# A change to a kernel

A Trainium2 kernel in Tile. Each change is traced through the code before it is run; then its result is given, and at the end why.

## The inputs

From the reference program:

~~~python
D_MODEL = 2048
BATCH = 1
SEQ = 256
DEPTH = 1
GRID_W = 64
CTX_LEN = 256
HEAD_DIM = 128
N_Q_HEADS = 16
N_KV_HEADS = 4
Q_PER_KV = N_Q_HEADS // N_KV_HEADS
WINDOW = 128
BLOCK = 128
ROPE_THETA = 10000.0
GLA_HEADS = 4
GLA_DK = D_MODEL // 2 // GLA_HEADS
GLA_DV = D_MODEL // GLA_HEADS
GLA_LOWRANK = 16
GLA_GATE_NORM = 16.0
GLA_CHUNK = 64
D_FF = 5632
CONV_W = 3
EPS = 1e-6
ATTN_WIDTH = N_Q_HEADS * HEAD_DIM
KV_WIDTH = N_KV_HEADS * HEAD_DIM
GLA_K_WIDTH = GLA_HEADS * GLA_DK
GLA_V_WIDTH = GLA_HEADS * GLA_DV
IN_SPLITS = (ATTN_WIDTH, KV_WIDTH, KV_WIDTH, GLA_K_WIDTH, GLA_K_WIDTH, GLA_V_WIDTH, GLA_V_WIDTH,
             GLA_LOWRANK, GLA_LOWRANK, D_MODEL, D_MODEL)
IN_WIDTH = sum(IN_SPLITS)
kernel_name = "hybrid_swa_gla_convffn_prefix_dit"
_drawn_inputs = setup_inputs
def setup_inputs(seed: int = 0) -> dict:
    key = jax.random.key(seed)
    ks = jax.random.split(key, 24)
    D, L = D_MODEL, DEPTH
    def nrm(k, shape, s):
        return jax.random.normal(k, shape, jnp.float32) * s
    return {
        "x": nrm(ks[0], (BATCH, SEQ, D), 1.0),
        "c": nrm(ks[1], (BATCH, D), 1.0),
        "ctx": nrm(ks[2], (BATCH, CTX_LEN, D), 1.0),
        "c_ctx": nrm(ks[3], (D,), 1.0),
        "w_mod": nrm(ks[4], (L, D, 6 * D), 0.5 * D ** -0.5),
        "b_mod": nrm(ks[5], (L, 6 * D), 0.02),
        "g_mix": 1.0 + nrm(ks[6], (L, D), 0.05),
        "w_in": nrm(ks[7], (L, D, IN_WIDTH), D ** -0.5),
        "q_norm": 1.0 + nrm(ks[8], (L, HEAD_DIM), 0.05),
        "k_norm": 1.0 + nrm(ks[9], (L, HEAD_DIM), 0.05),
        "attn_sink": nrm(ks[10], (L, N_Q_HEADS), 0.5),
        "w_gate_f": nrm(ks[11], (L, GLA_LOWRANK, GLA_K_WIDTH), GLA_LOWRANK ** -0.5),
        "b_gate_f": nrm(ks[12], (L, GLA_K_WIDTH), 0.1),
        "w_gate_b": nrm(ks[13], (L, GLA_LOWRANK, GLA_K_WIDTH), GLA_LOWRANK ** -0.5),
        "b_gate_b": nrm(ks[14], (L, GLA_K_WIDTH), 0.1),
        "gla_norm": 1.0 + nrm(ks[15], (L, GLA_DV), 0.05),
        "w_attn_o": nrm(ks[16], (L, ATTN_WIDTH, D), ATTN_WIDTH ** -0.5),
        "w_gla_o": nrm(ks[17], (L, GLA_V_WIDTH, D), GLA_V_WIDTH ** -0.5),
        "w_out": nrm(ks[18], (L, D, D), D ** -0.5),
        "g_ffn": 1.0 + nrm(ks[19], (L, D), 0.05),
        "w_up": nrm(ks[20], (L, D, 2 * D_FF), D ** -0.5),
        "conv_w": nrm(ks[21], (L, CONV_W, 2 * D_FF), CONV_W ** -0.5),
        "conv_b": nrm(ks[22], (L, 2 * D_FF), 0.02),
        "w_down": nrm(ks[23], (L, D_FF, D), D_FF ** -0.5),
    }
def setup_inputs(seed=0):
    import zlib
    import numpy as np
    out = dict(_drawn_inputs(seed))
    spreads = {}
    factors = {'b_mod': 2.771,
     'g_mix': 4.929,
     'q_norm': 8.0,
     'k_norm': 8.0,
     'attn_sink': 8.0,
     'w_gate_f': 3.885,
     'b_gate_f': 8.0,
     'w_gate_b': 4.315,
     'b_gate_b': 8.0,
     'gla_norm': 8.0,
     'g_ffn': 3.663,
     'conv_b': 8.0}
    for name, (base, spread) in spreads.items():
        noise = np.random.default_rng([zlib.crc32(name.encode()), seed]).standard_normal(out[name].shape)
        drawn = base * np.exp(spread * noise) if base else spread * noise
        out[name] = __import__('jax').numpy.asarray(drawn.astype(out[name].dtype))
    for name, factor in factors.items():
        out[name] = (out[name] * factor).astype(out[name].dtype)
    return out
~~~

## The kernel

This version passes the check below. Parts that the changes do not touch are left out, as marked.

~~~python
from contextlib import ExitStack
import numpy as np
import concourse.bass as bass
import concourse.tile as tile
from concourse import mybir
F32 = mybir.dt.float32
F32R = mybir.dt.float32r
U8 = mybir.dt.uint8
AF = mybir.ActivationFunctionType
ALU = mybir.AluOpType
AX = mybir.AxisListType
PSUM = bass.MemoryType.PSUM
P = 128
D = 2048
T = 256
KT = D // P
HD = 128
GRID_W = 64
EPS = 1e-6
NEG = -3.0e38
QA, KA, VA, QB, KB, VB, RB = 0, 2048, 2560, 3072, 4096, 5120, 7168
LR, GA, GB = 9216, 9248, 11296
DFF = 5632
SCALE = HD ** -0.5
def layer_kernel(ctx, tc, A, out):
    nc = tc.nc
    V, S, G, PE = nc.vector, nc.scalar, nc.gpsimd, nc.tensor
    pool = lambda *a, **k: ctx.enter_context(tc.tile_pool(*a, **k))
    cst = pool(name="cst", bufs=1)
    big = pool(name="big", bufs=16)
    wr = pool(name="wr", bufs=7)
    wh = pool(name="wh", bufs=3)
    f2 = pool(name="f2", bufs=1)
    sm = pool(name="sm", bufs=4)
    dram = pool(name="dram", bufs=1, space=bass.MemoryType.DRAM)
    acc = pool(name="acc", bufs=4, space=PSUM)
    ps = pool(name="ps", bufs=1, space=PSUM)
    w_in = A["w_in"][0]
    w_mod = A["w_mod"][0]
    F2_BUFS = {"fa": 4, "fb": 4, "fc": 6}
    def M(name, shape, dt=F32):
        return big.tile(shape, dt, name=name, tag="M")
    def W2(tag, name, shape, dt=F32):
        return f2.tile(shape, dt, name=name, tag=tag, bufs=F2_BUFS[tag])
    def bank(name, shape=(P, 512), side=False):
        return ps.tile(list(shape), F32, name=name, tag="side" if side else "main", bufs=3 if side else 1)
    def split(hi, lo, src):
        S.activation(hi, src, AF.Copy)
        return V.tensor_tensor(lo, src, hi.bitcast(F32), op=ALU.subtract).ins
    def in_order(*ins):
        for a, b in zip(ins, ins[1:]):
            tc.add_manual_dep(b, a.name, mybir.DependencyInfo(
                mybir.DependencyClass.NoSync, mybir.DependencyReason.DATA), reason="order")
    last, pin = [None], [None]
    opening = []
    def pe_seq(i):
        if opening and opening[0] is not i.ins:
            in_order(opening[0], i.ins)
            opening[:] = [i.ins]
        return i
    def mm(*a, **k):
        r = pe_seq(PE.matmul(*a, **k))
        last[0] = r.ins
        return r
    def after(i):
        if pin[0] is not None:
            tc.add_manual_dep(i.ins, pin[0].name, mybir.DependencyInfo(
                mybir.DependencyClass.NoSync, mybir.DependencyReason.DATA), reason="place among the products")
        return i
    def mm_b(*a, **k):
        return pe_seq(after(PE.matmul(*a, **k)))
    def turn_b(*a):
        return pe_seq(after(PE.transpose(*a)))
    chain = [None]
    def load(dst, src):
        d = nc.sync.dma_start(dst, src).ins
        if chain and chain[-1] is None:
            chain[:] = [d]
        elif chain:
            tc.add_manual_dep(d, chain[-1].name, mybir.DependencyInfo(
                mybir.DependencyClass.NoSync, mybir.DependencyReason.DATA), reason="order of loads")
            chain[:] = [d]
        return d
    ident = cst.tile([P, P], F32, name="ident")
    load(ident, A["k_ident"])
    x00 = M("x00", [P, D])
    load(x00, A["x"][0][0:P, :])
    crow = sm.tile([32, P], F32, name="crow", tag="t128", bufs=2)
    nc.scalar.dma_start(crow[0:16, :], A["c"][0].rearrange("(k p) -> k p", p=P))
    nc.scalar.dma_start(crow[16:32, :], A["c_ctx"].rearrange("(k p) -> k p", p=P))
    sel = cst.tile([P, 34], F32, name="sel")
    G.dma_start(sel, A["k_sel"])
    ones = cst.tile([P, P], F32, name="ones")
    V.memset(ones, 1.0)
    silu_c = S.activation(crow, crow, AF.Silu)
    with tc.issue_after(silu_c.ins):
        S.preload_act_table_set("natural_log_exp_and_others")
    cS = W2("fb", "cS", [P, KT, 32])
    V.memset(cS, 0.0)
    csd = dram.tile([KT, P], F32, name="csd")
    G.dma_start(csd, crow[0:16, :])
    pt = bank("pc0", (P, 32))
    PE.transpose(pt, crow, ident[:32, :32])
    for i in range(2):
        V.tensor_copy(cS[:, :, i], pt[:, 16 * i:16 * i + 16])
    def columns(name, parts, eng=G, put=None):
        rows = sm.tile([P, P], F32, name="rows", tag="t128", bufs=2)
        n = 0
        for ap in parts:
            k = ap.shape[0] // P
            eng.dma_start(rows[n:n + k, :], ap.rearrange("(k p) -> k p", p=P))
            n += k
        t = cst.tile([P, n], F32, name=name)
        def turn():
            pt = bank("pt_" + name, (P, P))
            turn_b(pt[:, :n], rows[:n, :], ident[:n, :n])
            V.tensor_copy(t, pt[:, :n])
        if put is None:
            turn()
        else:
            put(turn)
        return t
    turn_c1 = []
    c1 = columns("c1", [A["b_mod"][0], A["g_mix"][0], A["g_ffn"][0]], put=turn_c1.append)
    bmod, gmix, gffn = c1[:, 0:96], c1[:, 96:112], c1[:, 112:128]
    bg_steps = []
# ... lines 127 to 129 left out
    def defer(n, fn):
        later.append([n, fn])
    def flush():
        while later:
            later.pop(0)[1]()
    def aside():
        if beside:
            beside[2] += beside[1]
            while beside[2] >= 1.0:
                beside[2] -= 1.0
                next(beside[0], None)
    def midway():
        if beside:
            pin[0] = last[0]
            aside()
            pin[0] = None
    def tick():
# ... lines 147 to 154 left out
        bg_rate[1] += bg_rate[0]
        while bg_rate[1] >= 1.0 and bg_steps:
            bg_rate[1] -= 1.0
            bg_steps.pop(0)()
        pin[0] = None
    def wload(src):
        n = src.shape[0] // P
        raw = wr.tile([P, 2, 512], F32, name="raw", tag="raw")
        load(raw[:, 0:n, :], src.rearrange("(c p) d -> p c d", p=P))
        return raw
    hold, last_lo = [], [None]
    early, hold_hi = [], []
    def wsplit(src):
        if early and isinstance(early[0], tuple):
            return early.pop(0)
        return wsplit_raw(early.pop(0) if early else wload(src), src.shape[0] // P)
    def wsplit_raw(raw, n=2):
        with tc.high_priority():
            hi = wh.tile([P, 2, 512], F32R, name="whi", tag="whi")
            lo = wh.tile([P, 2, 512], F32R, name="wlo", tag="wlo")
            j = S.activation(hi[:, 0:n, :], raw[:, 0:n, :], AF.Copy).ins
            i = V.tensor_tensor(lo[:, 0:n, :], raw[:, 0:n, :], hi[:, 0:n, :].bitcast(F32), op=ALU.subtract).ins
            before = hold.pop(0) if hold else None
            if before is not None:
                in_order(before, i)
            before = hold_hi.pop(0) if hold_hi else None
            if before is not None:
                in_order(before, j)
            last_lo[0] = i
        return hi, lo
    def proj_nat(w, r0, c0, kts, lhs, evac, by_tile=False, mid=None):
        banks = [acc.tile([P, 512], F32, name="acc", tag="acc") for _ in lhs]
        mms = []
        for k0 in kts[::2]:
            tick()
            nk = min(2, kts[-1] + 1 - k0)
            hi, lo = wsplit(w[r0 + k0 * P:r0 + (k0 + nk) * P, c0:c0 + 512])
            def part0(i):
                for k in range(nk):
                    kt = k0 + k
                    ahi, alo = lhs[i](kt)
                    mm(banks[i], ahi, hi[:, k, :], start=(kt == kts[0]), stop=False)
                    mms.append(mm(banks[i], alo, hi[:, k, :], start=False, stop=False).ins)
            def part1(i):
                for k in range(nk):
                    kt = k0 + k
                    mms.append(mm(banks[i], lhs[i](kt)[0], lo[:, k, :], start=False,
                                         stop=(kt == kts[-1])).ins)
            if by_tile and k0 + nk > kts[-1]:
                for i in range(len(lhs)):
                    part0(i)
                    part1(i)
                    if i:
                        in_order(end, mms[-4])
                    end = mms[-1]
            else:
                for part in (part0, part1):
                    for i in range(len(lhs)):
                        part(i)
                    if part is part0:
                        (mid or midway)()
        for i in range(len(lhs)):
            evac(i, banks[i])
    def proj_T(w, c0, kts, rhs, evac, mid=None):
        n = len(rhs)
        per = 2 // n
        banks = [acc.tile([P, 512], F32, name="acc", tag="acc") for _ in range(4 // per)]
        for k0 in kts[::2]:
            tick()
            nk = min(2, kts[-1] + 1 - k0)
            hi, lo = wsplit(w[k0 * P:(k0 + nk) * P, c0:c0 + 512])
            for part in range(2):
                if part:
                    (mid or midway)()
                for f in range(4):
                    for k in range(nk):
                        kt = k0 + k
                        w_ = (lo if part else hi)[:, k, f * P:(f + 1) * P]
                        for i, r in enumerate(rhs):
                            b = (f % per) if n == 1 else i
                            o = banks[f // per][:, b * T:(b + 1) * T]
                            ahi, alo = r(kt)
                            mm(o, w_, ahi, start=(kt == kts[0] and b == 0 and part == 0),
                                      stop=(kt == kts[-1] and part == 1), skip_group_check=True)
                            if part == 0:
                                mm(o, w_, alo, start=False, stop=False, skip_group_check=True)
        for i in range(len(banks)):
            evac(i, banks[i])
    def proj_pair(w, c0, kts, pair, banks, evac):
        for k0 in kts[::2]:
            tick()
            nk = min(2, kts[-1] + 1 - k0)
            hi, lo = wsplit(w[k0 * P:(k0 + nk) * P, c0:c0 + 512])
            for f in range(4):
                for k in range(nk):
                    mm(banks[f], hi[:, k, f * P:(f + 1) * P], pair(k0 + k),
                                  start=(k0 + k == kts[0]), stop=False, skip_group_check=True)
            for f in range(4):
                for k in range(nk):
                    mm(banks[f][:, 0:T], lo[:, k, f * P:(f + 1) * P], pair(k0 + k)[:, 0, :],
                              start=False, stop=(k0 + k == kts[-1]), skip_group_check=True)
        for f in range(4):
            evac(f, banks[f])
    ALL = list(range(KT))
    def mod_both(part, t0, n, dst, put=None):
        a = []
        c0, w = part * D + t0 * P, n * P
        nk = 16 // n
        def step(k0):
            if k0 == 0:
                a.append(bank(f"pm{part}_{t0}", (P, w), side=True))
            raw = M("mraw", [P, nk, w])
            load(raw, w_mod[k0 * P:(k0 + nk) * P, c0:c0 + w].rearrange("(c p) d -> p c d", p=P))
            for k in range(nk):
                kt = k0 + k
                q = 32 * (kt % 4)
                mm_b(a[0][q:q + 32, :], cS[:, kt, :], raw[:, k, :], start=(kt < 4), stop=(kt >= 12))
            if k0 == KT - nk:
                tr = W2("fb", "mtr", [P, n, 4, 32])
                V.transpose(tr.rearrange("p a b c -> p (a b c)"), a[0])
                a.append(tr)
                if put is not None:
                    put(end)
        def end():
            pc = bank(f"pcol{part}_{t0}", (32, n * 4, 2))
            mm_b(pc, sel[:, 0:32], a[1].rearrange("p a b c -> p (a b) c")[:, :, 0:2], start=True, stop=True)
            pv = pc.rearrange("p (a b) c -> p b c a", b=4)
            for b4 in range(4):
                V.tensor_copy(dst[32 * b4:32 * b4 + 32, :, t0:t0 + n], pv[:, b4, :, :])
            b0 = part * 16 + t0
            d = dst[:, :, t0:t0 + n]
            V.tensor_tensor(d, d, bmod[:, b0:b0 + n].unsqueeze(1).to_broadcast([P, 2, n]), op=ALU.add)
        steps = [lambda k0=k0: step(k0) for k0 in range(0, KT, nk)]
        return steps if put is not None else steps + [end]
    def mod_latent(parts, begin=None):
        seq = [(part, dst, h, j) for h in range(2) for part, dst in parts for j in range(KT)]
        raws, row = {}, []
        def get(i):
            if 0 <= i < len(seq) and i not in raws:
                part, _, h, j = seq[i]
                raws[i] = wr.tile([P, 2, 512], F32, name="raw", tag="raw").rearrange("p a b -> p (a b)")
                load(raws[i], A["w_modT"][part - 2, h, j])
        def half(h):
            row[:] = [f2.tile([P, 1024], F32, name="csrow", tag="mod", bufs=1)]
            load(row[0], csd[8 * h:8 * h + 8, :].rearrange("k p -> (k p)").partition_broadcast(P))
        def step(i):
            part, dst, h, j = seq[i]
            get(i)
            get(i + 1)
            d = dst[:, j:j + 1]
            b0 = part * 16 + j
            i0 = V.tensor_tensor_reduce(out=raws[i], in0=raws[i], in1=row[0], scale=1.0,
                                        scalar=d if h else bmod[:, b0:b0 + 1],
                                        op0=ALU.mult, op1=ALU.add, accum_out=d).ins
            if begin is not None and i == 0:
                in_order(begin, i0)
            in_order(last_lo[0], i0)
        n = len(seq) // 2
        idle_ = lambda: None
        return ([lambda: half(0), idle_] + [lambda i=i: step(i) for i in range(n)]
                + [lambda: half(1), idle_] + [lambda i=i: step(i) for i in range(n, 2 * n)])
    def rows_from_cols(name, col):
        pt = bank("pt_" + name, (KT, P), side=True)
        turn_b(pt, col, ident)
        row = sm.tile([KT, P], F32, name="row", tag="t128", bufs=2)
        S.activation(row, pt, AF.Copy)
        d = dram.tile([KT, P], F32, name="d" + name)
        G.dma_start(d, row)
        r = M(name, [P, D])
        G.dma_start(r, d.rearrange("k p -> (k p)").partition_broadcast(P))
        return r
    shift1 = cst.tile([P, 2, KT], F32, name="shift1")
    scale1 = cst.tile([P, 2, KT], F32, name="scale1")
    shift2 = cst.tile([P, KT], F32, name="shift2")
    scale2 = cst.tile([P, KT], F32, name="scale2")
    gcol1 = cst.tile([P, KT], F32, name="gcol1")
    gcol2 = cst.tile([P, KT], F32, name="gcol2")
    def rms_scale(ss, n, shape):
        v = sm.tile(shape, F32, name="msq", tag="msq")
        r = sm.tile(shape, F32, name="rstd", tag="rstd")
        t = sm.tile(shape, F32, name="newt", tag="newt")
        V.tensor_scalar(v, ss, 1.0 / n, EPS, op0=ALU.mult, op1=ALU.add)
        S.activation(r, v, AF.Ln)
        S.activation(r, r, AF.Exp, scale=-0.5)
        V.tensor_tensor(t, r, r, op=ALU.mult)
        V.tensor_tensor(t, t, v, op=ALU.mult)
        V.tensor_scalar(t, t, -0.5, 1.5, op0=ALU.mult, op1=ALU.add)
        V.tensor_tensor(r, r, t, op=ALU.mult)
        return r
    groups = [(0, 2), (2, 2), (4, 4), (8, 4), (12, 4)]
    mods = [[mod_both(part, t0, n, dst, put) for part, dst in ((1, scale1), (0, shift1))]
            for (t0, n), put in zip(groups, [None, None] + 3 * [lambda fn: defer(0, fn)])]
    xr = [M(f"xr{i}", [P, 8, T]) for i in range(4)]
    rrow1 = []
    kbt = M("kb0", [P, 4, 512])
    vb0 = M("vb0", [P, 4, 512])
    def load_tokens(s):
        x = []
        for t in range(2):
            x_ = x00
            if s or t:
                x_ = M(f"x{s}{t}", [P, D])
                load(x_, A["ctx" if s else "x"][0][t * P:(t + 1) * P, :])
            x.append(x_)
        return x
    def square(eng, x_, t, ss):
        junk = (kbt, vb0)[t].rearrange("p a b -> p (a b)")
        if eng is S:
            return S.activation(junk, x_, AF.Square, accum_out=ss[:, t:t + 1]).ins
        return V.scalar_tensor_tensor(junk, x_, 1.0, x_, op0=ALU.mult, op1=ALU.mult,
                                      accum_out=ss[:, t:t + 1]).ins
    def turn_tokens(s, t, x_):
        for g in range(4):
            pt = bank("ptx", (P, 4, P), side=True)
            for k in range(4):
                kt = g * 4 + k
                i = PE.transpose(pt[:, k, :], x_[:, kt * P:(kt + 1) * P], ident)
                if not s + t + kt:
                    opening[:] = [i.ins]
                pe_seq(i)
            dst = xr[2 * s + g // 2][:, (g % 2) * 4:(g % 2) * 4 + 4, t * P:(t + 1) * P]
            if g % 2:
                i = V.tensor_copy(dst, pt).ins
            else:
                S.activation(dst, pt, AF.Copy)
        return i
    def factors(ss):
        cols = rms_scale(ss, D, [P, 2])
        dgs = [sm.tile([P, P], F32, name="dg", tag="t128", bufs=2) for _ in range(2)]
        for t in range(2):
            V.tensor_scalar(dgs[t], ident, cols[:, t:t + 1], None, op0=ALU.mult)
        return dgs
    def factor_row(s, dgs):
        pr = bank("pr", (P, T), side=True)
        for t in range(2):
            pe_seq(PE.matmul(pr[:, t * P:(t + 1) * P], ones[:, 0:P], dgs[t], start=True, stop=True))
        r = W2("fa", f"rrow{s}", [P, T])
        S.activation(r, pr, AF.Copy)
        rrow1.append(r)
    def h_tok(s, t):
        return lambda kt: (hh[s][kt // 8][:, kt % 8, t * P:(t + 1) * P],
                           hl[s][kt // 8][:, kt % 8, t * P:(t + 1) * P])
    def h_all(s):
        return lambda kt: (hh[s][kt // 8][:, kt % 8, :], hl[s][kt // 8][:, kt % 8, :])
    h_x = [h_tok(0, 0), h_tok(0, 1)]
    h_xc = h_x + [h_tok(1, 0), h_tok(1, 1)]
    def affine_split(hi, lo, xk, row, scale, shift):
        a = V.scalar_tensor_tensor(xk, xk, scale, row, op0=ALU.mult, op1=ALU.mult)
        S.activation(hi, xk, AF.Identity, bias=shift)
        b = V.scalar_tensor_tensor(lo, xk, shift, hi.bitcast(F32), op0=ALU.add, op1=ALU.subtract)
        return a.ins, b.ins
    def affine_scale(s, t0, n):
        sc = scale1[:, s, t0:t0 + n]
        V.scalar_tensor_tensor(sc, sc, 1.0, gmix[:, t0:t0 + n], op0=ALU.add, op1=ALU.mult)
        for kt in range(t0, t0 + n):
            xk = xr[2 * s + kt // 8][:, kt % 8, :]
            V.scalar_tensor_tensor(xk, xk, scale1[:, s, kt:kt + 1], rrow1[s], op0=ALU.mult, op1=ALU.mult)
    def affine_shift(s, t0, n):
        for kt in range(t0, t0 + n):
            xk = xr[2 * s + kt // 8][:, kt % 8, :]
            sh = shift1[:, s, kt:kt + 1]
            hi, lo = hh[s][kt // 8][:, kt % 8, :], hl[s][kt // 8][:, kt % 8, :]
            j = S.activation(hi, xk, AF.Identity, bias=sh).ins
            i = V.scalar_tensor_tensor(lo, xk, sh, hi.bitcast(F32), op0=ALU.add, op1=ALU.subtract).ins
        return i, j
    def add_to(dst, first):
        def evac(i, b):
            if first:
                S.activation(dst(i), b, AF.Copy)
            else:
                V.tensor_tensor(dst(i), dst(i), b, op=ALU.add)
        return evac
    hh, hl = [[], []], [[], []]
    def more_h(half):
        for s in range(2):
            hh[s].append(M(f"h{s}{half}hi", [P, 8, T], F32R))
            hl[s].append(M(f"h{s}{half}lo", [P, 8, T], F32R))
    warm = acc.tile([P, 512], F32, name="warm", tag="acc")
    def idle(n):
        for _ in range(n):
            pe_seq(PE.transpose(warm[:, 0:P], ident, ident))
    x_t = load_tokens(0)
    sums = [sm.tile([P, 2], F32, name="ss0", tag="ss0", bufs=2) for _ in range(2)]
    square(S, x_t[0], 0, sums[0])
    i = turn_tokens(0, 0, x_t[0])
    in_order(i, square(V, x_t[1], 1, sums[0]))
    turn_tokens(0, 1, x_t[1])
    turn_c1[0]()
    (a0, a1, ea), (b0, b1, eb) = mods[0]
    a0()
    dgs = factors(sums[0])
    a1()
    factor_row(0, dgs)
    idle(8)
    ea()
    b0()
    affine_scale(0, *groups[0])
    idle(12)
    b1()
    idle(6)
    eb()
    idle(14)
    more_h(0)
    qb0 = [W2("fc", "qb0", [P, 512]) for _ in range(4)]
    kts = ALL[0:2]
    early.extend(wload(w_in[0:2 * P, QB + j * 512:QB + j * 512 + 512]) for j in range(2))
    x_t = load_tokens(1)
    raws = [wload(w_in[0:2 * P, c:c + 512]) for c in (KB, VB)]
    i, j = affine_shift(0, *groups[0])
    hold.append(i)
    hold_hi.extend([None, j])
    proj_T(w_in, QB, kts, [h_all(0)], add_to(lambda i: qb0[i], True))
    sq0 = square(S, x_t[0], 0, sums[1])
    sq1 = square(V, x_t[1], 1, sums[1])
    proj_T(w_in, QB + 512, kts, [h_all(0)], add_to(lambda i: qb0[2 + i], True))
    in_order(last_lo[0], sq1)
    hold_hi.append(sq0)
    hold.append(sq1)
    early.append(wsplit_raw(raws[0]))
    dgs = factors(sums[1])
    for t in range(2):
        turn_tokens(1, t, x_t[t])
    early.append(wsplit_raw(raws[1]))
    (a0, a1, ea), (b0, b1, eb) = mods[1]
    a0()
    factor_row(1, dgs)
    a1()
    affine_scale(1, *groups[0])
    affine_shift(1, *groups[0])
    def mid_k():
        ea()
        b0()
        for s in range(2):
            affine_scale(s, *groups[1])
    def mid_v():
        eb()
        hi.append(affine_shift(0, *groups[1])[1])
    def evac_v(i, b):
        if i < 2:
            V.tensor_copy(vb0[:, i, :], b)
        else:
            in_order(hi[0], S.activation(vb0[:, i, :], b, AF.Copy).ins)
    hi = []
    proj_T(w_in, KB, kts, [h_all(0), h_all(1)], add_to(lambda i: kbt[:, i, :], True), mid=mid_k)
    b1()
    early.extend(wload(w_in[2 * P:4 * P, c:c + 512]) for c in (QB, QB + 512, KB, VB))
    proj_nat(w_in, 0, VB, kts, h_xc, evac_v, mid=mid_v)
    affine_shift(1, *groups[1])
    for gi, (t0, n) in enumerate(groups):
        if gi == 0:
            continue
        kts = ALL[t0:t0 + n]
        flush()
        while bg_steps:
            bg_steps.pop(0)()
        flush()
        if gi + 1 < len(groups):
            bg_steps.extend(mods[gi + 1][0] + mods[gi + 1][1])
            ticks = 4 * ((n + 1) // 2)
            bg_rate[:] = [(1.4 if gi > 1 else 1.0) * len(bg_steps) / ticks + 0.01, 0.0]
        if t0 == 8:
            more_h(1)
        for s in range(2):
            if gi > 1:
                affine_scale(s, t0, n)
                affine_shift(s, t0, n)
            if s == 0:
                for j in range(2):
                    proj_T(w_in, QB + j * 512, kts, [h_all(0)], add_to(lambda i, j=j: qb0[2 * j + i], False))
        proj_T(w_in, KB, kts, [h_all(0), h_all(1)], add_to(lambda i: kbt[:, i, :], False))
        proj_nat(w_in, 0, VB, kts, h_xc, add_to(lambda i: vb0[:, i, :], False), mid=flush if gi == 1 else None)
        opening.clear()
    chain.clear()
    cw0 = columns("cw0", [A["conv_w"][0, 0], A["b_gate_f"][0], A["b_gate_b"][0]])
    nbg = cw0[:, 88:104]
    V.tensor_scalar(nbg, nbg, -1.0, None, op0=ALU.mult)
    lmask = cst.tile([P, 7, P], U8, name="lmask")
    lm = M("lm", [P, 7, P])
    G.dma_start(lm, A["k_lmask"])
    V.tensor_copy(lmask, lm)
    wtm = M("wtm", [P, 1024])
    for j in range(4):
        G.dma_start(wtm[32 * j:32 * j + 16, :], A["w_gate_f"][0])
        G.dma_start(wtm[32 * j + 16:32 * j + 32, :], A["w_gate_b"][0])
    wgl = M("wgl", [P, 2048], F32R)
    wg = wgl[:, 0:1024]
    lr = wgl[:, 1024:2048].rearrange("p (d t) -> p d t", d=2)
    S.activation(wg, wtm, AF.Copy)
    V.tensor_tensor(wg[64:P, :], wtm[64:P, :], wg[64:P, :].bitcast(F32), op=ALU.subtract)
    wlr = W2("fb", "wlr", [P, KT, 32])
    G.dma_start(wlr, w_in[:, LR:LR + 32].rearrange("(k p) d -> p k d", p=P))
    pl = bank("plr")
    for k4 in range(4):
        for s in range(2):
            for part in (hh, hl):
                for k in range(4):
                    kt = 4 * k4 + k
                    PE.matmul(pl[32 * k:32 * k + 32, s * T:(s + 1) * T], wlr[:, kt, :],
                              part[s][kt // 8][:, kt % 8, :].bitcast(F32),
                              start=(k4 == 0 and s == 0 and part is hh),
                              stop=(k4 == 3 and part is hl), skip_group_check=True)
    lrp = W2("fb", "lrp", [P, 512])
    S.activation(lrp, pl, AF.Copy)
    pl = bank("plr2")
    for j in range(4):
        PE.matmul(pl[32 * j:32 * j + 32, :], sel[:, 0:32], lrp, start=True, stop=True)
    for d in range(2):
        mk = sel[:, 32 + d:33 + d]
        S.activation(lr[:, d, :], pl, AF.Identity, scale=mk)
        for q in (32, 96):
            r = lr[q:q + 32, d, :]
            V.scalar_tensor_tensor(r, pl[q:q + 32, :], mk[q:q + 32, :], r.bitcast(F32),
                                   op0=ALU.mult, op1=ALU.subtract)
    ssg = sm.tile([P, 4, 2], F32, name="ssg", bufs=1)
    og = []
    def q_evac(half):
        def eq(i, b):
            S.activation(qbt[:, half * 4 + 2 * i:half * 4 + 2 * i + 2, :],
                         b.rearrange("p (f t) -> p f t", f=2), AF.Copy, scale=1.0 / 16)
        return eq
    def gla_A(h, kb, qb, res):
        k_ = kb[:, (h % 2) * 2:(h % 2) * 2 + 2, 0:T]
        kc = kb[:, (h % 2) * 2:(h % 2) * 2 + 2, T:2 * T]
        q_ = qb[:, 2 * h:2 * h + 2, :]
        R = M("segs", [P, 4, 2, T])
        PF, SB, SX, PX = (R[:, i] for i in range(4))
        G.memset(R[:, 2:4], 0.0)
        gc = []
        for d in range(2):
            g_ = W2("fc", "gc", [P, 2, T])
            for dt in range(2):
                f = 2 * h + dt
                pz = bank("pz", side=True)
                mm_b(pz, wg[:, f * P:(f + 1) * P], lr[:, d, :], start=True, stop=True)
                b = nbg[:, d * 8 + f:d * 8 + f + 1]
                e = W2("fb", "ge", [P, 512])
                S.activation(e, pz, AF.Abs, scale=-1.0, bias=b)
                mn = W2("fb", "gm", [P, 512])
                S.activation(mn, pz, AF.Relu, scale=-1.0, bias=b)
                S.activation(e, e, AF.Exp, scale=-1.0)
                S.activation(e, e, AF.Ln, bias=ones[:, 0:1])
                V.tensor_tensor((PF if d == 0 else SB)[:, dt, :], mn[:, 0:T], e[:, 0:T], op=ALU.add)
                G.tensor_tensor(g_[:, dt, :], mn[:, T:2 * T], e[:, T:2 * T], op=ALU.add)
            gc.append(g_)
            yield
        at = sm.tile([P, 2, P], F32, name="at", tag="at", bufs=1)
        pa = bank("pa", (P, 2, P), side=True)
        for t in range(2):
            for dt in range(2):
                mm_b(pa[:, t, :], k_[:, dt, t * P:(t + 1) * P], q_[:, dt, t * P:(t + 1) * P],
                          start=(dt == 0), stop=(dt == 1))
        V.tensor_scalar(at, pa, 2.0, None, op0=ALU.mult)
        def halves(x, m):
            v = x.rearrange("p d (n two h) -> p (d n) two h", two=2, h=m)
            return v[:, :, 0, :], v[:, :, 1, :]
        def products(lv, q2, k2):
            pa = bank("pa", (P, 2, P), side=True)
            for t in range(2):
                tq = t if lv < 7 else 1 - t
                for dt in range(2):
                    mm_b(pa[:, t, :], k2[:, dt, t * P:(t + 1) * P],
                              q2[:, dt, tq * P:(tq + 1) * P], start=(dt == 0), stop=(dt == 1))
            if lv < 7:
                V.copy_predicated(at, lmask[:, lv:lv + 1, :].to_broadcast([P, 2, P]), pa)
            else:
                split(ats[0][:, 0], ats[0][:, 1], at)
                split(ats[1][:, 0], ats[1][:, 1], pa)
# ... lines 622 to 658 left out
        tot = sm.tile([P, 2], F32, name="tot", tag="tot", bufs=2)
# ... lines 660 to 666 left out
        for dt in range(2):
            S.activation(kf[:, dt, :], kf[:, dt, :], AF.Exp, scale=1.0 / 16, bias=tot[:, dt:dt + 1])
        S.activation(kg, kg, AF.Exp, scale=-1.0 / 16)
        V.tensor_tensor(kf, kf, kc, op=ALU.mult)
        V.tensor_tensor(kg, kg, kc, op=ALU.mult)
        yield
        yield
        pa = bank("pa", (P, 2, T), side=True)
        for t in range(2):
            for i, (kk, qq) in enumerate(((kf, q2), (kg, q3))):
                for dt in range(2):
                    mm_b(pa[:, t, :], kk[:, dt, t * P:(t + 1) * P], qq[:, dt, :],
                              start=(i == 0 and dt == 0), stop=(i == 1 and dt == 1))
        atc = [W2("fc", "atc", [P, 2, T], F32R) for _ in range(2)]
        split(atc[0], atc[1], pa)
        res.extend((ats, atc))
    def gla_o(h, a, vh, vl):
# ... lines 684 to 686 left out
        for t in range(2):
            po = bank("po", side=True)
            n = 0
            for s in range(4):
# ... lines 691 to 696 left out
                for x_, y_ in ((ah, vh), (ah, vl), (al, vh)):
                    mm_b(po, x_, y_[:, s, :], start=(n == 0), stop=(n == 11))
                    n += 1
            S.activation(og[h // 2][:, h % 2, t, :], po, AF.Copy)
            junk = W2("fb", "junk", [P, 512])
            S.activation(junk, po, AF.Square, accum_out=ssg[:, h, t:t + 1])
    def v_block(c0, name):
        vh, vl = M(name + "h", [P, 4, 512], F32R), M(name + "l", [P, 4, 512], F32R)
        proj_nat(w_in, 0, c0, ALL, h_xc, lambda i, b: split(vh[:, i, :], vl[:, i, :], b))
        return vh, vl
    bg_steps.extend(mod_latent(((3, shift2), (4, scale2), (2, gcol1))))
# ... lines 708 to 711 left out
    def with_gla(h, kb, block):
        res = []
        beside[:] = [gla_A(h, kb, qbt, res), 0.85, 0.0]
        v = block()
        for _ in beside[0]:
            pass
        beside.clear()
        return res, v
    def kb_block():
        kb = M("kb1", [P, 4, 512])
        proj_T(w_in, KB + 512, ALL, [h_all(0), h_all(1)], lambda i, b: S.activation(kb[:, i, :], b, AF.Copy))
        return kb
    a, kb1 = with_gla(0, kbt, kb_block)
# ... lines 725 to 739 left out
    G.dma_start(rope, A["k_rope"])
    norms = W2("fb", "norms", [P, 2, P])
    G.dma_start(norms[:, 0, :], A["q_norm"][0].partition_broadcast(P))
    G.dma_start(norms[:, 1, :], A["k_norm"][0].partition_broadcast(P))
    sink = cst.tile([P, 16], F32, name="sink")
# ... lines 745 to 751 left out
    def norm_rope(b, r, t, tag):
# ... lines 753 to 756 left out
        s4 = sm.tile([P, 4], F32, name="s4", tag="s4")
        V.tensor_reduce(s4, sq.rearrange("p (h d) -> p h d", h=4), op=ALU.add, axis=AX.X)
        r4 = rms_scale(s4, HD, [P, 4])
        V.tensor_tensor(y, y, r4.unsqueeze(2).to_broadcast([P, 4, P]), op=ALU.mult)
# ... lines 761 to 768 left out
        V.tensor_tensor(z, z, y, op=ALU.add)
        return z
    kTh, kTl = M("kTh", [P, 4, 512], F32R), M("kTl", [P, 4, 512], F32R)
    def ka_evac(i, b):
        z = norm_rope(b, rk if i < 2 else None, i % 2, "fa")
        def turn():
            pt = bank("ptk", (P, 4, P))
            for h in range(4):
                turn_b(pt[:, h, :], z[:, h, :], ident)
            split(kTh[:, :, i * P:(i + 1) * P], kTl[:, :, i * P:(i + 1) * P], pt)
        defer(2 + i, turn)
# ... lines 780 to 783 left out
    def qa_block(g):
        qT = M("qT", [P, 2, 4, T], F32R)
        def evac(t, b):
            z = norm_rope(b, rq, t, "fc")
            def turn():
                pt = bank("ptq", (P, 4, P))
                for h in range(4):
                    turn_b(pt[:, h, :], z[:, h, :], ident)
                split(qT[:, 0, :, t * P:(t + 1) * P], qT[:, 1, :, t * P:(t + 1) * P], pt)
            defer(2 + t, turn)
        proj_nat(w_in, 0, QA + g * 512, ALL, h_x, evac)
        return qT
    def attend(g, qT):
# ... lines 797 to 799 left out
        for t in range(2):
            mx = sm.tile([P, 4], F32, name="mx", tag="mx")
            es = sm.tile([P, 4], F32, name="es", tag="es")
            ds_ = sm.tile([P, 4], F32, name="ds", tag="ds")
# ... lines 804 to 849 left out
    def ga_block():
        proj_nat(w_in, 0, GA, ALL, h_x, lambda t, b: S.activation(m1[0][t], b, AF.Copy))
# ... lines 852 to 854 left out
        for _ in beside[0]:
# ... lines 856 to 863 left out
    def to_T(src, hi, lo, j, t):
        pt = bank("pto", (P, 4, P), side=True)
        for k in range(4):
            turn_b(pt[:, k, :], src[:, k * P:(k + 1) * P], ident)
        q4 = slice((j % 2) * 4, (j % 2) * 4 + 4)
        split(hi[j // 2][:, q4, t * P:(t + 1) * P], lo[j // 2][:, q4, t * P:(t + 1) * P], pt)
    for j in range(4):
        def rb_evac(t, b, j=j):
            o_ = og[j // 2][:, j % 2, t, :]
            s_ = W2("fc", "sr", [P, 512])
            S.activation(s_, b, AF.Silu)
            V.scalar_tensor_tensor(o_, o_, rg[:, j, t:t + 1], glan, op0=ALU.mult, op1=ALU.mult)
            V.tensor_tensor(s_, s_, o_, op=ALU.mult)
            defer(4 + t, lambda: to_T(s_, gh, gl, j, t))
        proj_nat(w_in, 0, RB + j * 512, ALL, h_x, rb_evac)
    def tok(hi, lo, t):
        return lambda kt: (hi[kt // 8][:, kt % 8, t * P:(t + 1) * P],
                           lo[kt // 8][:, kt % 8, t * P:(t + 1) * P])
# ... lines 882 to 888 left out
    for j in range(4):
        if j:
            m1.append([W2("fc", "m1", [P, 512]) for _ in range(2)])
            proj_nat(w_in, 0, GA + j * 512, ALL, h_x, lambda t, b: S.activation(m1[-1][t], b, AF.Sigmoid))
        a1 = m1[-1]
        a2 = [W2("fc", "m2", [P, 512]) for _ in range(2)]
        def at_evac(t, b, a1=a1, j=j):
            if j == 0:
                S.activation(a1[t], a1[t], AF.Sigmoid)
            V.tensor_tensor(a1[t], b, a1[t], op=ALU.mult)
        proj_nat(A["w_attn_o"][0], 0, j * 512, ALL, [tok(oh, ol, 0), tok(oh, ol, 1)], at_evac)
        proj_nat(w_in, 0, GB + j * 512, ALL, h_x,
                 lambda t, b, a2=a2: sig.append(S.activation(a2[t], b, AF.Sigmoid)))
        def mg_evac(t, b, j=j, a1=a1, a2=a2):
            V.tensor_tensor(a2[t], b, a2[t], op=ALU.mult)
            V.tensor_tensor(a2[t], a2[t], a1[t], op=ALU.add)
            defer(3 + t, lambda: to_T(a2[t], mh, ml, j, t))
        proj_nat(A["w_gla_o"][0], 0, j * 512, ALL, [tok(gh, gl, 0), tok(gh, gl, 1)], mg_evac)
    with tc.issue_after(sig[-1].ins):
        S.preload_act_table_set("natural_log_exp_and_others")
# ... lines 909 to 916 left out
    V.scalar_tensor_tensor(scale2, scale2, 1.0, gffn, op0=ALU.add, op1=ALU.mult)
    ub = sm.tile([P, 4], F32, name="ub", bufs=1)
    def shifted(f, h):
        raw = wr.tile([P, 2, 512], F32, name="raw", tag="raw").rearrange("p a b -> p (a b)")
        load(raw, A["w_upT"][f, h])
        i = V.tensor_tensor_reduce(out=raw, in0=raw, in1=srow[0][:, h * 1024:h * 1024 + 1024], scale=1.0,
                                   scalar=ub[:, f:f + 1] if h else 0.0,
                                   op0=ALU.mult, op1=ALU.add, accum_out=ub[:, f:f + 1]).ins
        in_order(last_lo[0], i)
# ... lines 926 to 928 left out
    ss1 = sm.tile([P, 2, 4], F32, name="ss1", bufs=1)
    added, turned = [], []
    s1 = sm.tile([P, 2], F32, name="s1", bufs=1)
    def first_sums():
        V.tensor_reduce(s1, ss1[:, :, 0:3], op=ALU.add, axis=AX.X)
        V.tensor_scalar(s1, s1, 1.0 / D, EPS, op0=ALU.mult, op1=ALU.add)
    for j in range(4):
# ... lines 936 to 939 left out
        def wo_evac(t, b, j=j):
# ... lines 941 to 945 left out
            def turn():
                pt = bank("ptx1", (P, 4, P), side=True)
                for k in range(4):
                    turned[:] = [turn_b(pt[:, k, :], x1[t][:, j * 512 + k * P:j * 512 + (k + 1) * P],
                                              ident).ins]
                dst = x1T[j // 2][:, (j % 2) * 4:(j % 2) * 4 + 4, t * P:(t + 1) * P]
                S.activation(dst, pt, AF.Copy)
                if t == 0:
                    return
                for kt in range(4 * j, 4 * j + 4):
                    xk, sc = x1T[kt // 8][:, kt % 8, :], scale2[:, kt:kt + 1]
                    hi, lo = xs[j][:, kt % 4, 0, :], xs[j][:, kt % 4, 1, :]
                    S.activation(hi, xk, AF.Identity, scale=sc)
                    V.scalar_tensor_tensor(lo, xk, sc, hi.bitcast(F32), op0=ALU.mult, op1=ALU.subtract)
            defer((3 if j < 3 else 1) + t, turn)
        proj_nat(A["w_out"][0], 0, j * 512, ALL, [tok(mh, ml, 0), tok(mh, ml, 1)], wo_evac,
                 by_tile=(j == 3))
    fac = sm.tile([P, 2, 4], F32, name="fac", bufs=1)
    rrow = W2("fb", "rrow", [P, T])
    small, dgs = [], []
    for t in range(2):
        v_, r_, q_, c_ = (fac[:, t, i:i + 1] for i in range(4))
        x_ = ss1[:, t, 3:4]
        small.append(V.tensor_scalar(v_, x_, 1.0 / D, s1[:, t:t + 1], op0=ALU.mult, op1=ALU.add).ins)
        S.activation(r_, x_, AF.Ln, scale=1.0 / D, bias=s1[:, t:t + 1])
        S.activation(r_, r_, AF.Exp, scale=-0.5)
        small.append(V.scalar_tensor_tensor(q_, r_, r_, v_, op0=ALU.mult, op1=ALU.mult).ins)
        small.append(V.tensor_scalar(c_, q_, -0.5, 1.5, op0=ALU.mult, op1=ALU.add).ins)
        dg = sm.tile([P, P], F32, name="dg", tag="t128", bufs=2)
        small.append(V.tensor_scalar(dg, ident, r_, c_, op0=ALU.mult, op1=ALU.mult).ins)
# ... lines 976 to 978 left out
    def second_norm():
        pr = bank("pr2", (P, T), side=True)
        for t in range(2):
            mm_b(pr[:, t * P:(t + 1) * P], ones[:, 0:P], dgs[t], start=True, stop=True)
        S.activation(rrow, pr, AF.Copy)
        for kt in range(KT):
            affine_split(h2[kt // 4][:, kt % 4, 0, :], h2[kt // 4][:, kt % 4, 1, :], x1T[kt // 8][:, kt % 8, :],
                         rrow, scale2[:, kt:kt + 1], shift2[:, kt:kt + 1])
# ... lines 987 to 989 left out
    def up_banks(side):
        if side == 0:
            return [acc.tile([P, 512], F32, name="acc", tag="acc") for _ in range(4)]
        return [bank("accs", side=(f > 0)) for f in range(4)]
    cb, = more
    w_up, w_down = A["w_up"][0], A["w_down"][0]
    for half, blocks in enumerate((range(0, 6), range(6, 11))):
# ... lines 997 to 999 left out
        for i, j in enumerate(blocks):
            u = [[W2("fc", "u", [P, 2, T]) for _ in range(2)] for _ in range(2)]
            def up_evac(f, b, side, j=j, u=u, i=i, ah=ah, al=al):
                p_ = f // 2
                uu = u[side][p_]
                d = uu[:, f % 2, :]
                fi = side * 44 + j * 4 + f
                us = W2("fa", "us", [P, T])
                S.activation(us, b[:, T:2 * T], AF.Copy)
                V.tensor_tensor(us, b[:, 0:T], us, op=ALU.add)
                if fi < 4:
                    V.tensor_tensor(us, us, rrow, op=ALU.mult)
                    S.activation(us, us, AF.Identity, bias=ub[:, f:f + 1])
                S.activation(d, us, AF.Identity, scale=cw1[:, fi:fi + 1], bias=cb[:, fi:fi + 1])
                V.scalar_tensor_tensor(d[:, 1:T], us[:, 0:T - 1], cw0[:, fi:fi + 1], d[:, 1:T],
                                       op0=ALU.mult, op1=ALU.add)
                V.scalar_tensor_tensor(d[:, 0:T - 1], us[:, 1:T], cw2[:, fi:fi + 1], d[:, 0:T - 1],
                                       op0=ALU.mult, op1=ALU.add)
                if f % 2 == 0:
                    return
                if side == 0:
                    S.activation(uu, uu, AF.Silu)
                else:
                    V.tensor_tensor(uu, uu, u[0][p_], op=ALU.mult)
                    q = slice((i % 2) * 4 + 2 * p_, (i % 2) * 4 + 2 * p_ + 2)
                    split(ah[i // 2][:, q, :], al[i // 2][:, q, :], uu)
            for side in range(2):
                src = h2 if j or side else xs
                proj_pair(w_up, side * DFF + j * 512, ALL, lambda kt, src=src: src[kt // 4][:, kt % 4, :, :],
                          up_banks(side), lambda f, b, side=side: up_evac(f, b, side))
        if half == 0:
            assert not bg_steps
# ... lines 1032 to 1034 left out
        for j in range(4):
            def dn_evac(t, b, j=j, half=half, gate2=gate2):
                js = slice(j * 512, (j + 1) * 512)
                y = W2("fc", "yd", [P, 512])
                a_ = V.tensor_tensor(y, b, gate2[:, js], op=ALU.mult).ins
                if half == 0:
                    V.tensor_tensor(x1[t][:, js], x1[t][:, js], y, op=ALU.add)
                else:
                    if j == 3:
                        in_order(*ends, a_)
                    ends[:] = [V.tensor_tensor(y, x1[t][:, js], y, op=ALU.add).ins]
                    nc.sync.dma_start(out[0, t * P:(t + 1) * P, js], y)
            proj_nat(w_down, blocks[0] * 512, j * 512, list(range(n * 4)), [tok(ah, al, 0), tok(ah, al, 1)],
                     dn_evac, by_tile=(half == 1 and j == 3))
def _consts():
    p = np.arange(P)
    ident = np.eye(P, dtype=np.float32)
    sel = np.zeros((P, 34), np.float32)
    sel[p, p % 32] = 1.0
    sel[:, 32] = p % 32 < 16
    sel[:, 33] = p % 32 >= 16
    lmask = np.zeros((P, 7, P), np.float32)
    for lv in range(7):
        lmask[:, lv, :] = ((p[:, None] >> lv) ^ (p[None, :] >> lv)) == 1
    amask = np.zeros((P, 2, 512), np.float32)
    amask[:, 0, P:2 * P] = np.where(p[None, :] <= p[:, None], 0.0, NEG)
    amask[:, 1, 0:P] = np.where(p[None, :] >= p[:, None], 0.0, NEG)
    t = np.arange(T)
    n_freq = HD // 4
    inv = (np.float32(10000.0) ** (-np.arange(n_freq, dtype=np.float32) / np.float32(n_freq))).astype(np.float32)
    row = (t // GRID_W).astype(np.float32)
    col = (t % GRID_W).astype(np.float32)
    ang = np.concatenate([row[:, None] * inv, col[:, None] * inv], axis=1).astype(np.float32)
    c, s = np.cos(ang), np.sin(ang)
    tab = np.stack([np.concatenate([c, c], 1), np.concatenate([-s, s], 1)], axis=1).astype(np.float32)
    rope = np.ascontiguousarray(tab.reshape(2, P, 2, P).transpose(1, 0, 2, 3))
    return {"k_ident": ident, "k_sel": sel, "k_lmask": lmask,
            "k_amask": amask, "k_rope": rope}
_INS = ["x", "c", "ctx", "c_ctx", "w_mod", "b_mod", "g_mix", "w_in", "q_norm", "k_norm", "attn_sink",
        "w_gate_f", "b_gate_f", "w_gate_b", "b_gate_b", "gla_norm", "w_attn_o", "w_gla_o", "w_out",
        "g_ffn", "w_up", "conv_w", "conv_b", "w_down"]
def kernel(**inputs):
    import concourse.bacc as bacc
    from concourse.bass_utils import run_bass_kernel_spmd
    nc = bacc.Bacc("TRN2", target_bir_lowering=False, num_devices=1,
                   dynamic_dma_scratch_size=4096)
    arrays, aps = {}, {}
    data = {n: np.asarray(inputs[n]) for n in _INS}
    w_mod = np.asarray(data["w_mod"])
    data["w_modT"] = w_mod[0, :, 2 * D:].T.reshape(4, KT, P, 2, 1024).transpose(0, 3, 1, 2, 4)
    data["w_mod"] = w_mod[:, :, :2 * D]
    data["w_upT"] = data["w_up"][0, :, 0:512].T.reshape(4, P, 2, 1024).transpose(0, 2, 1, 3)
    data.update(_consts())
    for name, v in data.items():
        a = np.ascontiguousarray(v)
        arrays[f"in_{name}"] = a
        aps[name] = nc.dram_tensor(f"in_{name}", a.shape, mybir.dt.from_np(a.dtype), kind="ExternalInput").ap()
    out = nc.dram_tensor("out_0", (1, T, D), F32, kind="ExternalOutput").ap()
    with tile.TileContext(nc) as tc:
        with ExitStack() as ctx:
            layer_kernel(ctx, tc, aps, out)
    r = run_bass_kernel_spmd(nc, [arrays], core_ids=[0])
    return r.results[0]["out_0"]
~~~

## The check

Each version is built for the chip and then run in the instruction-level simulator with its race detector on. The run must end, and the outputs must be finite and agree with the reference within bounds. A version can fail by a data race, a semaphore race, a deadlock, NaN or inf, wrong values, a read of memory that it has not written, or a refusal by the build. The simulator fills memory that was never written with NaN and refuses most reads of bytes that still belong to an earlier tile. Tile gives a tile its slot at its first write; tiles of one tag take their slots in the order in which the code first writes them, while other ready work may be reordered; a deadlock over slots is found when the kernel is built. The race detector takes semaphore waits and drains, with what follows from them, as order. Queue order serves between TensorE's matmuls and transposes, except in the row-tile case below; on another engine it does not order a compute instruction's write after an earlier compute instruction's read, whatever the distance. It also counts as data races, when nothing orders them, two engines on one PSUM bank and 32-partition quadrant, reads included; two matmuls from different row tiles of one tiling mode into one bank and quadrant; and two Pool instructions in which different Q7 cores both read or both write the same 16 partitions, the cores being counted from each operand's start partition. A wait on an engine's compute instruction covers its earlier compute instructions. Most reads of SBUF or PSUM bytes last written under another tensor's name are refused, padding included.

## Change 1, to the kernel above

~~~diff
--- before.py
+++ after.py
@@ -460,6 +460,16 @@
     early.extend(wload(w_in[0:2 * P, QB + j * 512:QB + j * 512 + 512]) for j in range(2))
     x_t = load_tokens(1)
     raws = [wload(w_in[0:2 * P, c:c + 512]) for c in (KB, VB)]
+    wlr = W2("fb", "wlr", [P, KT, 32])
+    load(wlr.rearrange("p k d -> p (k d)"), A["k_wlr"])
+    pl = bank("plr")
+    def low_rank(kts):
+        for kt in kts:
+            q = 32 * (kt % 4)
+            for s in range(2):
+                pe_seq(PE.matmul(pl[q:q + 32, s * T:(s + 1) * T], wlr[:, kt, :],
+                                 xr[2 * s + kt // 8][:, kt % 8, :], start=(kt < 4 and s == 0),
+                                 stop=(kt >= 12), skip_group_check=True))
     i, j = affine_shift(0, *groups[0])
     hold.append(i)
     hold_hi.extend([None, j])
@@ -500,6 +510,7 @@
     early.extend(wload(w_in[2 * P:4 * P, c:c + 512]) for c in (QB, QB + 512, KB, VB))
     proj_nat(w_in, 0, VB, kts, h_xc, evac_v, mid=mid_v)
     affine_shift(1, *groups[1])
+    low_rank(kts)
     for gi, (t0, n) in enumerate(groups):
         if gi == 0:
             continue
@@ -523,11 +534,11 @@
                     proj_T(w_in, QB + j * 512, kts, [h_all(0)], add_to(lambda i, j=j: qb0[2 * j + i], False))
         proj_T(w_in, KB, kts, [h_all(0), h_all(1)], add_to(lambda i: kbt[:, i, :], False))
         proj_nat(w_in, 0, VB, kts, h_xc, add_to(lambda i: vb0[:, i, :], False), mid=flush if gi == 1 else None)
+        low_rank(kts)
         opening.clear()
     chain.clear()
-    cw0 = columns("cw0", [A["conv_w"][0, 0], A["b_gate_f"][0], A["b_gate_b"][0]])
+    cw0 = columns("cw0", [A["conv_w"][0, 0], A["b_gate_f"][0], A["b_gate_b"][0]], put=turn_c1.append)
     nbg = cw0[:, 88:104]
-    V.tensor_scalar(nbg, nbg, -1.0, None, op0=ALU.mult)
     lmask = cst.tile([P, 7, P], U8, name="lmask")
     lm = M("lm", [P, 7, P])
     G.dma_start(lm, A["k_lmask"])
@@ -541,20 +552,17 @@
     lr = wgl[:, 1024:2048].rearrange("p (d t) -> p d t", d=2)
     S.activation(wg, wtm, AF.Copy)
     V.tensor_tensor(wg[64:P, :], wtm[64:P, :], wg[64:P, :].bitcast(F32), op=ALU.subtract)
-    wlr = W2("fb", "wlr", [P, KT, 32])
-    G.dma_start(wlr, w_in[:, LR:LR + 32].rearrange("(k p) d -> p k d", p=P))
-    pl = bank("plr")
-    for k4 in range(4):
-        for s in range(2):
-            for part in (hh, hl):
-                for k in range(4):
-                    kt = 4 * k4 + k
-                    PE.matmul(pl[32 * k:32 * k + 32, s * T:(s + 1) * T], wlr[:, kt, :],
-                              part[s][kt // 8][:, kt % 8, :].bitcast(F32),
-                              start=(k4 == 0 and s == 0 and part is hh),
-                              stop=(k4 == 3 and part is hl), skip_group_check=True)
+    pb = bank("plb", (P, 2), side=True)
+    for kt in ALL:
+        q = 32 * (kt % 4)
+        PE.matmul(pb[q:q + 32, :], wlr[:, kt, :], shift1[:, :, kt], start=(kt < 4), stop=(kt >= 12))
+    pbs = sm.tile([P, 2], F32, name="pbs", bufs=1)
+    S.activation(pbs, pb, AF.Copy)
     lrp = W2("fb", "lrp", [P, 512])
-    S.activation(lrp, pl, AF.Copy)
+    for s in range(2):
+        S.activation(lrp[:, s * T:(s + 1) * T], pl[:, s * T:(s + 1) * T], AF.Identity, bias=pbs[:, s:s + 1])
+    turn_c1[1]()
+    V.tensor_scalar(nbg, nbg, -1.0, None, op0=ALU.mult)
     pl = bank("plr2")
     for j in range(4):
         PE.matmul(pl[32 * j:32 * j + 32, :], sel[:, 0:32], lrp, start=True, stop=True)
@@ -1084,6 +1092,7 @@
     data["w_modT"] = w_mod[0, :, 2 * D:].T.reshape(4, KT, P, 2, 1024).transpose(0, 3, 1, 2, 4)
     data["w_mod"] = w_mod[:, :, :2 * D]
     data["w_upT"] = data["w_up"][0, :, 0:512].T.reshape(4, P, 2, 1024).transpose(0, 2, 1, 3)
+    data["k_wlr"] = data["w_in"][0, :, LR:LR + 32].reshape(KT, P, 32).transpose(1, 0, 2).reshape(P, KT * 32)
     data.update(_consts())
     for name, v in data.items():
         a = np.ascontiguousarray(v)
~~~

### Trace

1. The diff, hunk by hunk.
- Hunk 1: `wlr` moves up to before group 0's first projection. It is tag "fb" (4 slots), [128, 16, 32], loaded on the sync queue from the new `k_wlr`. `pl = bank("plr")` moves up too, with no `side`, so it has tag "main" with bufs=1. `low_rank(kts)` is new: fp32 matmuls from `wlr` and `xr` into quadrant 32*(kt%4), columns s*256.
- Hunk 2: `low_rank(kts)` for kt 0, 1 after group 0's second `affine_shift`.
- Hunk 3: `low_rank(kts)` at the end of each group 1 to 4. The `cw0` turn is put off into `turn_c1`, and the negation of `nbg` goes with it.
- Hunk 4: the old loop over `hh`, `hl` goes. `pb` (side) takes `wlr` times `shift1`, `pbs` is its copy, `lrp` is evacuated with that bias, and then come the `cw0` turn, the negation and `plr2`.
- Hunk 5: host array `k_wlr`, [128, 512].

2. Host layout. `w_in[0, :, 9216:9248]` is [2048, 32]; the reshape gives (16, 128, 32), the transpose (128, 16, 32), and then [128, 512]. Element (p, k*32+d) is row k*128+p, the same as the old "(k p) d -> p k d". The destination view "p (k d)" is contiguous. `data` is made into `aps` after this line, so `A["k_wlr"]` exists. The load writes all 512 columns of `wlr` under its own name before the first matmul, so no byte is left unwritten.

3. Does `low_rank` compute the same sum? The old code used hi + lo, which is `xk + shift`, with `xk` already multiplied by scale and row. `affine_shift` writes `hi` and `lo` and does not write `xk`, so `xr` still holds the scaled value after it. In group 0 both streams have been through `affine_scale`, at `affine_scale(0, *groups[0])` and `affine_scale(1, *groups[0])`. Group 1 is scaled in `mid_k`, and groups 2 to 4 inside the loop. The missing shift term is added through `pb`. The algebra agrees.

4. Accumulation flags on `pl`.
- First trip, kt=0, s=0: q=0, `start` is true and clears the bits of quadrant 0 in the bank. With s=1, columns 256:512, no start: the bits are clear, so it overwrites.
- kt=1 does the same in quadrant 1; kt=2, 3 (group 1) start quadrants 2 and 3.
- A middle trip, kt=6: q=64, no start, adds. Last, kt=15: q=96, stop.
- The Trainium skill's PSUM page says a `first_mm` clears the whole bank only on the quadrants written, so quadrants 2 and 3 starting later leave 0 and 1 alone. All have K=128 and so share one row tile. This closes.

5. "fb" slots. `cS` is held through all the mod steps. Group 0's two `mtr` tiles come before `wlr`; after that `cS` and `wlr` hold two, leaving two for each group's pair of `mtr`. A pair is read by its two `end` calls, and `flush()` at the head of each trip runs any that remain before the next group's steps are queued. Two slots are enough for a pair, and the later `lrp` comes when `cS` and `mtr` are finished. No cycle follows from this tag.

6. The "main" bank. `bank` sets `tag="side" if side else "main", bufs=3 if side else 1`, so one tile at a time holds the only main slot. Does anything ask for it while `pl` lives? `pl` takes it at its first write, `low_rank([0, 1])` after group 0. It is last read by `S.activation(lrp[:, s * T:(s + 1) * T], pl[:, s * T:(s + 1) * T], AF.Identity, ...)`, after all five groups. Users of the tag, in order:
- `pc0` and `pt_c1` (turned by `turn_c1[0]()`): before group 0, released.
- `pcol1_0`, `pcol0_0` (`ea()`, `eb()` of `mods[0]`): before, released.
- `pcol1_2`, `pcol0_2`: `ea()` in `mid_k`, `eb()` in `mid_v`, both traced before `low_rank([0, 1])`. Released by the four `V.tensor_copy` reads in `end`.
- `mods[2]`, `mods[3]`, `mods[4]`: `end` has `pc = bank(f"pcol{part}_{t0}", (32, n * 4, 2))`, again with no `side=True`. These are traced during groups 1 to 3.

7. Following trip gi=1. `bg_steps.extend(mods[2][0] + mods[2][1])` queues the steps for t0=4. The last of each calls `put(end)`, which is `defer(0, fn)`. `tick` is partly left out, but whether it, the `mid=flush` or the `flush()` and drain at the head of gi=2 runs the callback, it runs after `low_rank([0, 1])` has been traced and before `low_rank` of gi=2. So `pcol1_4` is the next main tile first written after `pl`, and tiles of one tag are first written in code order. It needs the slot `pl` holds.

8. Can `pl` be released first? Its release needs the `lrp` reads. Those need the whole sum, kt=4 to 15 included. The matmul for kt=4 reads `xr[0][:, 4, :]` after `affine_scale(s, 4, 4)`, which reads `scale1[:, s, 4:8]`. Those columns are written only by `end` of part 1, t0=4: `V.tensor_copy(dst[32 * b4:32 * b4 + 32, :, t0:t0 + n], pv[:, b4, :, :])`, out of `pcol1_4`.
- So `pcol1_4` waits for the slot of `pl`; `pl` waits for `lrp`; `lrp` waits for the kt=4 product; that waits for `scale1`; `scale1` waits for `pcol1_4`.
- No reordering breaks this, because every link is a data dependence or the slot itself. In the old code `plr` was opened after the loop, when every `pcol` was finished.

9. Could the slot be double through another tag? PSUM is `acc` 4 + side 3 + main 1 = 8 banks, all of them, so there is no spare bank, and bufs=1 is literal. The diff leaves `end` unchanged. The cycle stands.

10. The rest, briefly. `pt_cw0` now asks for main in `turn_c1[1]()` after the `lrp` reads, and `plr2` after that; this order would be sound. `rows` of `cw0` keeps a "t128" slot (2) until the turn, with no other t128 tile printed between. `nbg` is negated after the tile copy, as a read of written data. `pb` is [128, 2], start for kt<4 in four quadrants, read by ScalarE after stop; `pbs` is a legal [128, 1] bias per stream. `shift1[:, :, kt]` is a strided fp32 SBUF operand. No illegal operand is found that would stop the build earlier.

11. Weighing. The only fault is the single main bank held by `pl` across groups 1 to 4 while `pcol` tiles need it. It holds on every schedule, and slot deadlocks are found when the kernel is built, before any value is computed. The forecast is a deadlock, with `pcol1_4` as the tile that cannot get its slot.

Verdict before the run: it deadlocks (chance of passing: 3 in 100).

### Result

The version deadlocked.

~~~text
DeadlockException: Deadlock detected!
Tile csrow_7484 (needed by I-7485, InstDMACopy from kernel.py::76) is waiting for a slot of tag 'mod' of pool 'f2' (bufs=1); all of that tag's slots are held by csrow_2386.
Tile rows_7537 (needed by I-7538, InstDMACopy from kernel.py::111) is waiting for a slot of tag 't128' of pool 'sm' (bufs=2); all of that tag's slots are held by rows_2058, rows_7534.
Tile pcol1_4_743 (needed by I-744, InstMatmult from kernel.py::71) is waiting for a slot of tag 'main' of pool 'ps' (bufs=1); all of that tag's slots are held by plr_321.
Tile mraw_972 (needed by I-973, InstDMACopy from kernel.py::76) is waiting for a slot of tag 'M' of pool 'big' (bufs=16); all of that tag's slots are held by h00hi_299, h00lo_300, h10hi_301, h10lo_302, kb0_117, mraw_751, mraw_757, mraw_823, mraw_829, mraw_896, mraw_932, vb0_118, xr0_113, xr1_114, xr2_115, xr3_116.
Tile whi_940 (needed by I-942, InstActivation from kernel.py::175) is waiting for a slot of tag 'whi' (without tag= or offset=, a tile's tag is its name) of pool 'wh' (bufs=3); all of that tag's slots are held by whi_763, whi_837, whi_904.
If the tiles on a line above must be live at the same time, raise bufs= for their tag or give some of them another tag.
  line 1102, in kernel: with tile.TileContext(nc) as tc:
~~~

## Trying a fix

Steps 6 to 8 already found it. `plr_321` is the one main tile, held until the `lrp` reads, while `pcol1_4_743` needs that slot to produce `scale1[:, s, 4:8]` for kt 4. The sum must live on a bank outside the tag of the `pcol` tiles. The side tag has three, and between the first `low_rank(kts)` and `pb` its only other users are the `pm` tiles.

~~~diff
--- before.py
+++ after.py
@@ -463,5 +463,5 @@
     wlr = W2("fb", "wlr", [P, KT, 32])
     load(wlr.rearrange("p k d -> p (k d)"), A["k_wlr"])
-    pl = bank("plr")
+    pl = bank("plr", side=True)
     def low_rank(kts):
         for kt in kts:
~~~

The `pcol` tiles get the main bank back and free it after their four copies. `plr` takes one of three side banks, which leaves two for `pm` tiles that are filled one after another, and later one for `pb` beside `plr`. PSUM stays at 8 banks. The csrow, rows, mraw and whi waits look like consequences. The risk is a hidden fault in values or in the left-out `tick` lines; the flags and the algebra appear sound, so a pass is likely. Chance of passing: 88 in 100.

The patched version passed the check.

The pass confirms that the lone main slot, held across the groups, was the fault, and that the other waits followed from it. The patch cures it, adds no manual dependency and keeps the change; it leaves the `pm` tiles two side banks in the groups. "The sum must live on a bank outside the tag of the `pcol` tiles" is too strong: a second main bank, taken from the three side banks, would also break this wait with the sum left in that tag, but that is untested here. The patched version was not run on a chip.

## Why change 1 failed

Two tiles of one tag cannot share a single slot when the earlier one is released only after work that needs the later one. The slot count comes from `bufs=3 if side else 1`, the release from the two `lrp` reads after all groups. Before the change, `plr` was opened after the loop, when every `pcol` tile had been read.

On a chip. The build stops while the instructions are being ordered, so no program exists and nothing reaches a chip.

The trace in hindsight. The forecast was right. Steps 6 to 8 decided it: step 6 found the single "main" slot, and steps 7 and 8 closed the cycle. Two details are false, and the forecast rests on neither. Step 1 puts the first `low_rank(kts)` after group 0's second `affine_shift`, but the diff puts it after `affine_shift(1, *groups[1])`, which is group 1's. Step 8 says that only `end` writes those `scale1` columns, but `affine_scale` also rewrites them in place; their first write is still in `end`, so the cycle holds. Step 7 touched the partly left-out `tick`, but the `flush()` at the head of the next trip bounds the callback, so it did not rest on it. The build stopped before any value was computed, so the first result does not test steps 2 to 4; the patched version keeps their lines, and it passed. No second fault showed.

To carry over. When a change moves a PSUM tile's first write earlier so that it accumulates across a loop, list every later tile of its tag up to its last read, and check whether what feeds the accumulation needs one of them while bufs is too small to hold both.
